# Attention output path: softmax normalisation moved after the value product, with token-major head outputs and an extra PE transpose

A Trainium2 kernel in raw Bass, reviewed for correctness before it was run.

## The reference

~~~python
import jax, jax.numpy as jnp
from jax import lax
import numpy as np
D_MODEL = 1024
BATCH = 1
SEQ = 256
DEPTH = 2
N_A_LAYERS = DEPTH // 2
N_B_LAYERS = DEPTH - N_A_LAYERS
N_DENSE = (DEPTH + 1) // 2
N_MOE = DEPTH // 2
CONV_WIDTH = 3
ATT_GROUPS = ((128, 1), (512, 4), (2048, 16))
N_GROUPS = len(ATT_GROUPS)
HEAD_DIM = 64
HEADS_PER_GROUP = D_MODEL // 128
ATT_WIDTH = HEADS_PER_GROUP * HEAD_DIM
BLK = 128
D_FF = 11 * D_MODEL // 4
N_EXPERTS = 8
TOP_K = 2
D_EXPERT = 7 * D_MODEL // 2
ALPHA = (2.0 * DEPTH) ** 0.25
BETA = (8.0 * DEPTH) ** -0.25
LN_EPS = 1e-5
kernel_name = "hybrid_shortconv_dilatedattn_moe_deepnorm"
def layer_norm(x, g, b):
    xf = x.astype(jnp.float32)
    mu = jnp.mean(xf, axis=-1, keepdims=True)
    var = jnp.mean(jnp.square(xf - mu), axis=-1, keepdims=True)
    y = (xf - mu) * lax.rsqrt(var + LN_EPS) * g.astype(jnp.float32) + b.astype(jnp.float32)
    return y.astype(x.dtype)
def short_conv_mixer(x, w_in, conv_w, w_out):
    S = x.shape[1]
    gate_b, gate_c, u = jnp.split(jnp.einsum('bsd,dc->bsc', x, w_in), 3, axis=-1)
    u = gate_c * u
    up = jnp.pad(u, ((0, 0), (CONV_WIDTH - 1, 0), (0, 0)))
    conv = sum(conv_w[k] * up[:, k:k + S] for k in range(CONV_WIDTH))
    return jnp.einsum('bsc,cd->bsd', gate_b * conv, w_out)
def swiglu(x, w_gate, w_up, w_down):
    h = jax.nn.silu(jnp.einsum('bsd,df->bsf', x, w_gate)) * jnp.einsum('bsd,df->bsf', x, w_up)
    return jnp.einsum('bsf,fd->bsd', h, w_down)
def moe_swiglu(x, w_router, w_gate, w_up, w_down):
    logits = jnp.einsum('bsd,de->bse', x, w_router, preferred_element_type=jnp.float32)
    top_val, top_idx = lax.top_k(logits, TOP_K)
    gates = jax.nn.softmax(top_val, axis=-1)
    combine = jnp.einsum('bsk,bske->bse', gates,
                         jax.nn.one_hot(top_idx, N_EXPERTS, dtype=jnp.float32)).astype(x.dtype)
    out = jnp.zeros_like(x)
    for e in range(N_EXPERTS):
        out = out + combine[..., e:e + 1] * swiglu(x, w_gate[e], w_up[e], w_down[e])
    return out
def residue_blocks(t, d):
    B, S, H, E = t.shape
    L = -(-S // d)
    nblk = -(-L // BLK)
    Lp = nblk * BLK
    t = jnp.pad(t, ((0, 0), (0, d * Lp - S), (0, 0), (0, 0)))
    t = t.reshape(B, Lp, d, H, E).transpose(0, 2, 1, 3, 4)
    return t.reshape(B, d, nblk, BLK, H, E)
def from_residue_blocks(t, S):
    B, d, nblk, blk = t.shape[:4]
    rest = t.shape[4:]
    t = jnp.moveaxis(t.reshape((B, d, nblk * blk) + rest), 1, 2)
    return t.reshape((B, nblk * blk * d) + rest)[:, :S]
def banded(t):
    prev = jnp.pad(t, ((0, 0), (0, 0), (1, 0), (0, 0), (0, 0), (0, 0)))[:, :, :-1]
    return jnp.concatenate([prev, t], axis=3)
def band_mask(nblk, span):
    q = jnp.arange(BLK)[:, None]
    k = jnp.arange(2 * BLK)[None, :]
    dist = BLK + q - k
    n = jnp.arange(nblk)[:, None, None]
    return (dist >= 0) & (dist <= span) & ((n > 0) | (k >= BLK))
def shared_kv(x, kv_w):
    B, S, _ = x.shape
    kv = jnp.einsum('bsd,dc->bsc', x, kv_w).reshape(B, S, N_GROUPS, 2, HEADS_PER_GROUP, HEAD_DIM)
    blocks = []
    for g, (window, d) in enumerate(ATT_GROUPS):
        blocks.append((residue_blocks(kv[:, :, g, 0], d), residue_blocks(kv[:, :, g, 1], d)))
    return tuple(blocks)
def dilated_group_attention(q, k_res, v_res, d, span):
    S = q.shape[1]
    qb = residue_blocks(q, d)
    kb = banded(k_res)
    vb = banded(v_res)
    nblk = qb.shape[2]
    s = jnp.einsum('bdnqhe,bdnkhe->bdnhqk', qb, kb,
                   preferred_element_type=jnp.float32) * (HEAD_DIM ** -0.5)
    s = jnp.where(band_mask(nblk, span)[None, None, :, None], s, -jnp.inf)
    lse = jax.nn.logsumexp(s, axis=-1)
    p = jnp.exp(s - lse[..., None])
    o = jnp.einsum('bdnhqk,bdnkhe->bdnqhe', p.astype(vb.dtype), vb,
                   preferred_element_type=jnp.float32)
    o = from_residue_blocks(o, S)
    lse = from_residue_blocks(jnp.moveaxis(lse, 3, 4), S)
    return o, lse
def dilated_mixer(x, w_q, w_o, kv_blocks):
    B, S, _ = x.shape
    q = jnp.einsum('bsd,dc->bsc', x, w_q).reshape(B, S, N_GROUPS, HEADS_PER_GROUP, HEAD_DIM)
    outs, lses = [], []
    for g, (window, d) in enumerate(ATT_GROUPS):
        k_res, v_res = kv_blocks[g]
        o, lse = dilated_group_attention(q[:, :, g], k_res, v_res, d, window // d)
        outs.append(o)
        lses.append(lse)
    w = jax.nn.softmax(jnp.stack(lses, axis=-1), axis=-1)
    o = jnp.einsum('bshg,bshge->bshe', w, jnp.stack(outs, axis=3))
    o = o.reshape(B, S, ATT_WIDTH).astype(x.dtype)
    return jnp.einsum('bsc,cd->bsd', o, w_o)
def setup_inputs(seed: int = 0) -> dict:
    key = jax.random.key(seed)
    ks = jax.random.split(key, 16)
    D = D_MODEL
    def nrm(k, shape, fan_in, scale=1.0):
        return jax.random.normal(k, shape, jnp.float32) * (scale * fan_in ** -0.5)
    return {
        'x': jax.random.normal(ks[0], (BATCH, SEQ, D), jnp.float32),
        'a_w_in': nrm(ks[1], (N_A_LAYERS, D, 3 * D), D),
        'a_conv': nrm(ks[2], (N_A_LAYERS, CONV_WIDTH, D), CONV_WIDTH),
        'a_w_out': nrm(ks[3], (N_A_LAYERS, D, D), D, BETA),
        'kv_w': nrm(ks[4], (D, N_GROUPS * 2 * ATT_WIDTH), D),
        'b_w_q': nrm(ks[5], (N_B_LAYERS, D, N_GROUPS * ATT_WIDTH), D),
        'b_w_o': nrm(ks[6], (N_B_LAYERS, ATT_WIDTH, D), ATT_WIDTH, BETA),
        'ffn_w_gate': nrm(ks[7], (N_DENSE, D, D_FF), D),
        'ffn_w_up': nrm(ks[8], (N_DENSE, D, D_FF), D),
        'ffn_w_down': nrm(ks[9], (N_DENSE, D_FF, D), D_FF, BETA),
        'moe_w_router': nrm(ks[10], (N_MOE, D, N_EXPERTS), D),
        'moe_w_gate': nrm(ks[11], (N_MOE, N_EXPERTS, D, D_EXPERT), D),
        'moe_w_up': nrm(ks[12], (N_MOE, N_EXPERTS, D, D_EXPERT), D),
        'moe_w_down': nrm(ks[13], (N_MOE, N_EXPERTS, D_EXPERT, D), D_EXPERT, BETA),
        'ln_g': 1.0 + 0.02 * jax.random.normal(ks[14], (DEPTH, 2, D), jnp.float32),
        'ln_b': 0.02 * jax.random.normal(ks[15], (DEPTH, 2, D), jnp.float32),
    }
def reference(x, a_w_in, a_conv, a_w_out, kv_w, b_w_q, b_w_o, ffn_w_gate, ffn_w_up, ffn_w_down,
              moe_w_router, moe_w_gate, moe_w_up, moe_w_down, ln_g, ln_b):
    kv_blocks = None
    for l in range(DEPTH):
        if l < N_A_LAYERS:
            mix = short_conv_mixer(x, a_w_in[l], a_conv[l], a_w_out[l])
        else:
            if kv_blocks is None:
                kv_blocks = shared_kv(x, kv_w)
            j = l - N_A_LAYERS
            mix = dilated_mixer(x, b_w_q[j], b_w_o[j], kv_blocks)
        x = layer_norm(ALPHA * x + mix, ln_g[l, 0], ln_b[l, 0])
        i = l // 2
        if l % 2 == 0:
            ff = swiglu(x, ffn_w_gate[i], ffn_w_up[i], ffn_w_down[i])
        else:
            ff = moe_swiglu(x, moe_w_router[i], moe_w_gate[i], moe_w_up[i], moe_w_down[i])
        x = layer_norm(ALPHA * x + ff, ln_g[l, 1], ln_b[l, 1])
    return x
_drawn_inputs = setup_inputs
def setup_inputs(seed=0):
    import zlib
    import numpy as np
    out = dict(_drawn_inputs(seed))
    spreads = {}
    factors = {}
    for name, (base, spread) in spreads.items():
        noise = np.random.default_rng([zlib.crc32(name.encode()), seed]).standard_normal(out[name].shape)
        drawn = base * np.exp(spread * noise) if base else spread * noise
        out[name] = __import__('jax').numpy.asarray(drawn.astype(out[name].dtype))
    for name, factor in factors.items():
        out[name] = (out[name] * factor).astype(out[name].dtype)
    return out
~~~

## The kernel before

This version passed the check below.

Parts that the change does not touch are left out, as marked.

~~~python
from contextlib import ExitStack
import concourse.bass as bass
from concourse import mybir
F32 = mybir.dt.float32
F32R = mybir.dt.float32r
I32 = mybir.dt.int32
BF16 = mybir.dt.bfloat16
ALU = mybir.AluOpType
ACT = mybir.ActivationFunctionType
AX_X = mybir.AxisListType.X
P = 128
BANK = 512
ITEM = 2048
RAW = 6
SPLIT = 3
FAR = -1.0e30
class Chain:
    def __init__(self, eng, sem):
        self.eng, self.sem, self.n = eng, sem, 0
    def link(self, ins):
        ins.then_inc(self.sem, 1)
        self.n += 1
        self.eng.wait_ge(self.sem, self.n)
def hybrid_trunk(nc, x, a_w_in, a_conv, a_w_out, kv_w, b_w_q, b_w_o, ffn_w_gate, ffn_w_up, ffn_w_down,
                 moe_w_router, moe_w_gate, moe_w_up, moe_w_down, ln_g, ln_b, tables, out):
    _, SEQ, D = x.shape
    DEPTH = ln_g.shape[0]
    ALPHA = (2.0 * DEPTH) ** 0.25
    EPS = 1e-5
    F = ffn_w_gate.shape[2]
    E = moe_w_gate.shape[1]
    FE = moe_w_gate.shape[3]
    CW = a_conv.shape[1]
    AW = b_w_o.shape[1]
    HD = 64
    H = AW // HD
    NG = b_w_q.shape[2] // AW
    TT = SEQ // P
    KD = D // P
    HALF = D // BANK
    CH = 512
    CT = CH // P
    QI = 256
    assert TT == 2 and KD == 8 and HALF == 2 and CW == 3 and H == 8 and NG == 3 and E == 8
    assert KD * QI == ITEM and 2 * D == ITEM
    NCA = D // CH
    NFULL = F // CH
    assert F - NFULL * CH == QI
    NC = FE // CH
    assert NC * CH == FE and NC % 2 == 1
    PER_EXPERT = 6 * NC
    assert PER_EXPERT % (RAW + 1) == 0 and PER_EXPERT % SPLIT == 0 and RAW % SPLIT == 0
    SCALE = HD ** -0.5
    WARM = (10, 10, 14, 14, 5, 10)
    with ExitStack() as ctx:
        def sb(name, shape, dt=F32):
            return ctx.enter_context(nc.sbuf_tensor(name, shape, dt))
        def sem(name):
            return ctx.enter_context(nc.semaphore(name))
        raw = sb("raw", [P, RAW, ITEM])
        wh = sb("wh", [P, SPLIT, ITEM], F32R)
        wl = sb("wl", [P, SPLIT, ITEM], F32R)
        tok = sb("tok", [P, TT, D])
        chh = sb("chh", [P, KD, SEQ], F32R)
        chl = sb("chl", [P, KD, SEQ], F32R)
        parts = sb("parts", [P, 2, ITEM], F32R)
        res = sb("res", [P, TT, D])
        gb = sb("gb", [P, 2, D])
        tab = sb("tab", [P, 9, P])
        NPAR = (8 + CW) * KD
        pcol = sb("pcol", [P, NPAR])
        zero = sb("zero", [P, BANK], BF16)
        ones = sb("ones", [P, P])
        wr = sb("wr", [P, KD, E])
        flag = sb("flag", [P, 1], I32)
        stats = sb("stats", [P, TT, HALF, 6])
        mv = sb("mv", [P, TT, 4])
        soft = sb("soft", [P, 2, 4])
        lg = sb("lg", [P, TT, E])
        pr = sb("pr", [P, TT, E])
        prio = sb("prio", [P, E])
        hot = sb("hot", [P, 2, TT, E])
        top = sb("top", [P, 2, TT])
        pm = sb("pm", [P, TT])
        gate2 = sb("gate2", [P, 4, TT])
        sel = sb("sel", [P, E, TT])
        comb = sb("comb", [P, E, TT])
        rank = sb("rank", [P, E, TT])
        peak = sb("peak", [P, 1])
        arena = sb("arena", [P, 12288])
        cut = [0]
        def view(size, fresh=False):
            if fresh:
                cut[0] = 0
            a = arena[:, cut[0]:cut[0] + size]
            cut[0] += size
# ... lines 97 to 99 left out
        UPAD = SEQ + CW - 1
        gateB = view(CT * SEQ, True).rearrange("p (c t) -> p c t", c=CT)
        gateC = view(CT * SEQ).rearrange("p (c t) -> p c t", c=CT)
        upad = view(CT * UPAD).rearrange("p (c t) -> p c t", c=CT)
        conv = view(CT * SEQ).rearrange("p (c t) -> p c t", c=CT)
        mixh = parts[:, 0, :].rearrange("p (c t) -> p c t", c=KD)
        mixl = parts[:, 1, :].rearrange("p (c t) -> p c t", c=KD)
        chan = view(KD * SEQ, True).rearrange("p (c t) -> p c t", c=KD)
        sgd = view(CT * SEQ)
        hidh = parts[:, 0, :].rearrange("p (c t) -> p c t", t=SEQ)
        hidl = parts[:, 1, :].rearrange("p (c t) -> p c t", t=SEQ)
        NQ = NG * AW // P
        keyT = view(NQ * SEQ, True).rearrange("p (c t) -> p c t", c=NQ)
        qryT = view(NQ * SEQ).rearrange("p (c t) -> p c t", c=NQ)
        val = view(TT * NG * AW).rearrange("p (t n) -> p t n", t=TT)
        mask2 = view(2 * NG * SEQ).rearrange("p (b n) -> p b n", b=2)
        masked = [mask2[:, 0, :], mask2[:, 1, :], res[:, 0, 0:NG * SEQ], res[:, 1, 0:NG * SEQ]]
        probT = view(2 * NG * SEQ).rearrange("p (b n) -> p b n", b=2)
        atth = parts[:, 0, 0:H // 2 * SEQ].rearrange("p (c t) -> p c t", c=H // 2)
        attl = parts[:, 1, 0:H // 2 * SEQ].rearrange("p (c t) -> p c t", c=H // 2)
        view(KD * SEQ, True)
        pick = view(SEQ).rearrange("p (t s) -> p t s", t=TT)
        back = view(SEQ)
        sg = view(2 * CH).rearrange("p (b n) -> p b n", b=2)
        hid = view(CH)
        ye = view(D)
        wsel = view(SEQ).rearrange("p (t s) -> p t s", t=TT)
        raw_more = view(ITEM)
        xeh = parts[:, 0, 0:KD * P].rearrange("p (k s) -> p k s", k=KD)
        xel = parts[:, 1, 0:KD * P].rearrange("p (k s) -> p k s", k=KD)
        hTh = parts[:, 0, KD * P:KD * P + 2 * CH].rearrange("p (b n) -> p b n", b=2)
        hTl = parts[:, 1, KD * P:KD * P + 2 * CH].rearrange("p (b n) -> p b n", b=2)
        masks = tab[:, 0:6, :].rearrange("p (g k) s -> p g k s", k=2)
        ident = tab[:, 6, :]
        tri = tab[:, 7, :]
        slots = tab[:, 8, :]
        ps = ctx.enter_context(nc.psum_tensor("ps", [P, 8, BANK], F32))
        def banks(a, n):
            return ps[:, a:a + n, :].rearrange("p b n -> p (b n)")
# ... lines 139 to 147 left out
        conv_ok = sem("conv_ok")
        rank_ok = sem("rank_ok")
        xT_ps = sem("xT_ps")
        chan_a, chan_d = sem("chan_act"), sem("chan_dve")
        ch_high, ch_low = sem("ch_high"), sem("ch_low")
        gate_sb = sem("gate_sb")
        u_read = sem("u_read")
        mixT_ok = sem("mixT_ok")
        res_ok = sem("res_ok")
        var_ok, dev_ok = sem("var_ok"), sem("dev_ok")
        mix_part = sem("mix_part")
        norm_ok = sem("norm_ok")
        tok_ok = sem("tok_ok")
        silu_ok, hid_ok = sem("silu_ok"), sem("hid_ok")
        kq_ok, v_ok = sem("kq_ok"), sem("v_ok")
        sc_ps = sem("sc_ps")
        max_ok = sem("max_ok")
        exp_ok = sem("exp_ok")
        prob_ok = sem("prob_ok")
        pT_ps, pT_ok = sem("pT_ps"), sem("pT_ok")
        o_ps, o_ok = sem("o_ps"), sem("o_ok")
        log_ps, rank_ps = sem("log_ps"), sem("rank_ps")
        lgap_ok, lexp_ok = sem("lgap_ok"), sem("lexp_ok")
        sel_ok = sem("sel_ok")
        flag_ok = sem("flag_ok")
        pick_ok = sem("pick_ok")
        wsel_ok = sem("wsel_ok")
        wT_ps, wT_ok = sem("wT_ps"), sem("wT_ok")
        acc_ok = sem("acc_ok")
        xe_ps, xe_high, xe_ok = sem("xe_ps"), sem("xe_high"), sem("xe_ok")
        esilu, ehid = sem("esilu"), sem("ehid")
        ht_ps, ht_high, ht_ok = sem("ht_ps"), sem("ht_high"), sem("ht_ok")
        hsplit = sem("hsplit")
        msplit = sem("msplit")
        ye_ok = sem("ye_ok")
        comb_ps, comb_ok = sem("comb_ps"), sem("comb_ok")
        fin_ok, stored = sem("fin_ok"), sem("stored")
        block = ctx.enter_context(nc.Block())
        x_d = x[0].rearrange("(t p) d -> p t d", p=P)
# ... lines 187 to 222 left out
        dense_z = Phase(7)
        qkv_w = Phase(6, NG)
        att_o = Phase(2)
        ORDER = [("gate", 0), ("up", 0)]
# ... lines 227 to 230 left out
        AT = {what: 2 * n for n, what in enumerate(ORDER)}
        @block.sync
        def _(sp):
            def load(phase, k, view_, src, rnd=0):
                first = isinstance(rnd, int) and rnd == 0 and k < phase.ring
                if first and phase.slot(k) == RAW:
                    sp.wait_ge(mix_part, 2 * (HALF * TT - 1) + 1)
                elif not isinstance(rnd, int) or phase.done(k, rnd) >= RAW:
                    sp.wait_ge(low_ok, phase.done(k + 1 - (RAW if first else phase.ring), rnd))
                sp.dma_start(view_(phase.raw(k)), src).then_inc(landed[phase.slot(k)], 16)
            sp.dma_start(tab[:, 6:9, :], tables[6:9].rearrange("n p s -> p n s")).then_inc(tab_in, 16)
            for t in range(TT):
# ... lines 243 to 268 left out
            load(dense_z, 6, as_rows, rows(ffn_w_down[0], NFULL * CH))
            with sp.Fori(0, NG) as g:
                for q in range(2):
                    load(qkv_w, q, as_cols, cols(kv_w, g * (2 * AW) + q * QI), g)
# ... lines 273 to 296 left out
            for t in range(TT):
                for h in range(HALF):
                    d = slice(h * BANK, (h + 1) * BANK)
                    sp.wait_ge(fin_ok, HALF * t + h + 1)
                    sp.dma_start(out_d[:, t, d], res[:, t, d]).then_inc(stored, 16)
            sp.wait_ge(stored, 16 * TT * HALF)
        @block.gpsimd
# ... lines 304 to 323 left out
        def _(pe):
# ... lines 325 to 354 left out
            def tok_rows(phase, places, stationary, start, rnd=0, first=0):
                for q, n in enumerate(places):
                    w = [as_rows(a) for a in piece(phase, n, rnd)]
                    for i in range(2):
                        for t in range(TT):
                            for h in range(HALF):
                                last = rows_part(w, [a[:, first + 2 * q + i, :] for a in stationary], i, t, h,
                                                 start and q == 0 and i == 0, False)
                    last.then_inc(pieces, 1)
            def last_rows(n, phase, places, stationary, start, first=0):
                ws = []
                for t in range(TT):
                    for h in range(HALF):
                        for q, m in enumerate(places):
# ... lines 369 to 372 left out
                            for i in range(2):
                                last = rows_part(ws[q], [a[:, first + 2 * q + i, :] for a in stationary], i, t, h,
                                                 start and q == 0 and i == 0, q == 1 and i == 1)
                            if (t, h) == (TT - 1, HALF - 1):
                                last.then_inc(pieces, 1)
# ... lines 378 to 391 left out
            pe.wait_ge(par_in, 48)
            pe.transpose(ps[:, 0, 0:NPAR], prow[0:NPAR, :], ident[0:NPAR, 0:NPAR]).then_inc(par_t, 1)
            pe.wait_ge(par_done, 1)
            pe.wait_ge(ch_low, 2 * TT)
# ... lines 396 to 438 left out
            def values(q, g):
# ... lines 440 to 445 left out
                last.then_inc(pieces, 1)
            with pe.Fori(0, NG - 1) as g:
                keys_queries(g)
                values(0, g)
                values(1, g)
                pe.wait_ge(kq_ok, g * 2 + 2)
            keys_queries(NG - 1)
            values(0, NG - 1)
            units = [(pair, t, h) for pair in range(H // 2) for t in range(TT) for h in range(2)]
            def scores(n):
                pair, t, h = units[n]
                r = slice(HD * h, HD * h + HD)
                if n >= 2:
                    pe.wait_ge(max_ok, n - 1)
                w = (t + 1) * P
                o = banks(2 * (n % 2), 2).rearrange("p (g k) -> p g k", k=SEQ)
                for g in range(NG):
                    c = g * (AW // P) + pair
                    last = pe.matmul(o[:, g, 0:w], qryT[r, c, t * P:(t + 1) * P], keyT[r, c, 0:w], start=True, stop=True)
                last.then_inc(sc_ps, 1)
            def turn_probs(n):
                pair, t, h = units[n]
                pe.wait_ge(prob_ok, n + 1)
                if n >= 1:
                    pe.wait_ge(pT_ok, n)
                w = t + 1
                for g in range(NG):
                    for k in range(w):
                        m = g * w + k
                        last = pe.transpose(banks(4, 2)[:, m * P:(m + 1) * P], masked[n % 4][:, m * P:(m + 1) * P], ident)
                last.then_inc(pT_ps, 1)
            def outputs(n):
                pair, t, h = units[n]
                pe.wait_ge(pT_ok, n + 1)
                m = n // 2
                if h == 0 and m >= 2:
                    pe.wait_ge(o_ok, m - 1)
                w = t + 1
                for g in range(NG):
                    for k in range(w):
                        j = g * w + k
                        c = g * AW + (2 * pair + h) * HD
                        last = pe.matmul(ps[HD * h:HD * h + HD, 6 + m % 2, 0:P], val[:, k, c:c + HD],
                                         probT[:, n % 2, j * P:(j + 1) * P], start=(j == 0), stop=(j == NG * w - 1))
                last.then_inc(o_ps, 1)
            pe.wait_ge(kq_ok, NG * 2)
            scores(0)
            scores(1)
            values(1, NG - 1)
            pe.wait_ge(v_ok, NG + 1)
            N = len(units)
            for n in range(N + 3):
                if 2 <= n < N:
                    scores(n)
                if 2 <= n < N + 2:
                    turn_probs(n - 2)
                if n >= 3:
                    outputs(n - 3)
            pe.wait_ge(o_ok, H // 2 * TT)
            pe.wait_ge(max_ok, N)
            last_rows(2, att_o, (0, 1), (atth, attl), True)
            keep_warm(WARM[2])
            turn_normalised(2, 1)
            pe.wait_ge(wr_in, 16)
            for t in range(TT):
                pe.wait_ge(chan_d, TT * 3 + t + 1)
                pe.wait_ge(chan_a, TT * 3 + t + 1)
                for k in range(KD):
                    last = pe.matmul(ps[:, 0, t * E:(t + 1) * E], chan[:, k, t * P:(t + 1) * P], wr[:, k, :],
                                     start=(k == 0), stop=(k == KD - 1))
            last.then_inc(log_ps, 1)
            keep_warm(WARM[4])
            pe.wait_ge(sel_ok, 1)
            pe.matmul(ps[:, 1, 0:E], tri, sel[:, :, 0], start=True, stop=True)
            pe.matmul(ps[:, 1, E:2 * E], tri, sel[:, :, 1], start=True, stop=False)
            pe.matmul(ps[:, 1, E:2 * E], ones[:], sel[:, :, 0], start=False, stop=True)
            pe.matmul(ps[:, 1, 2 * E:3 * E], ones[:], sel[:, :, 0], start=True, stop=False)
# ... lines 523 to 530 left out
            def expert(j, final=False):
# ... lines 532 to 538 left out
                def turn_hid(c):
                    pe.wait_ge(ehid, j * NC + c + 1)
                    for i in range(CT):
                        last = pe.transpose(ps[:, 6, i * P:(i + 1) * P], hid[:, i * P:(i + 1) * P], ident)
                    last.then_inc(ht_ps, 1)
                def down(c):
                    pe.wait_ge(ht_ok, j * NC + c + 1)
                    for q in range(2):
                        hi, lo = (as_rows(w) for w in piece(expert_w, AT["down", c] + q, j))
                        for i in range(2):
                            n = 2 * q + i
                            b = slice(n * P, (n + 1) * P)
                            for h in range(HALF):
                                d = slice(h * BANK, (h + 1) * BANK)
                                last = product(ps[:, 4 + h, :], (hTh[:, c % 2, b], hTl[:, c % 2, b]),
                                               (hi[:, i, d], lo[:, i, d]), c == 0 and n == 0, c == NC - 1 and n == CT - 1)
                        last.then_inc(pieces, 1)
                pe.wait_ge(xe_ok, j + 1)
                for c in range(NC):
# ... lines 558 to 565 left out
                    if c == 2:
                        pe.wait_ge(wsel_ok, j + 1)
                        for t in range(TT):
                            last = pe.transpose(ps[:, 7, t * P:(t + 1) * P], wsel[:, t, :], ident)
                        last.then_inc(wT_ps, 1)
                turn_hid(NC - 1)
# ... lines 572 to 603 left out
        def _(act):
            G, B = 0, 4 * KD
# ... lines 606 to 610 left out
            def chan_tile(n, t):
                c = slice(t * P, (t + 1) * P)
                src = ps[:, 3 + 2 * t, :].rearrange("p (k t) -> p k t", t=P)
                act.wait_ge(xT_ps, HALF * (TT * n + t) + 2)
                if n == 0:
                    act.copy(chan[:, 4:8, c], src).then_inc(chan_a, 1)
                else:
                    for k in range(4, 8):
                        m = (n - 1) * KD + k
                        last = act.activation(chan[:, k, c], src[:, k - 4, :], ACT.Identity, scale=pcol[:, G + m:G + m + 1],
                                              bias=pcol[:, B + m:B + m + 1])
                    last.then_inc(chan_a, 1)
                if n < 3:
# ... lines 624 to 629 left out
            def scale_rows(n, t):
# ... lines 631 to 633 left out
                for h in range(HALF):
                    d = slice(h * BANK, (h + 1) * BANK)
                    act.activation(tok[:, t, d], res[:, t, d], ACT.Identity, scale=mv[:, t, 2:3],
                                   bias=mv[:, t, 3:4]).then_inc(norm_ok, 1)
            def normalise(n, phase, k):
                scale_rows(n, 0)
# ... lines 640 to 684 left out
            for k in (5, 6, 7):
                round_piece(dense_z, k)
            normalise(1, dense_z, 8)
            with act.Fori(0, NG) as g:
                round_piece(qkv_w, 2, g)
                round_piece(qkv_w, 3, g)
                act.wait_ge(pieces, qkv_w.done(2, g))
                act.copy(keyT[:, bass.ds(g * CT, CT), :], banks(0, 2).rearrange("p (c t) -> p c t", c=CT)).then_inc(kq_ok, 1)
                round_piece(qkv_w, 4, g)
                round_piece(qkv_w, 5, g)
                act.wait_ge(pieces, qkv_w.done(4, g))
                act.copy(qryT[:, bass.ds(g * CT, CT), :], banks(2, 2).rearrange("p (c t) -> p c t", c=CT)).then_inc(kq_ok, 1)
                round_piece(qkv_w, 6, g)
                round_piece(qkv_w, 7, g)
            def exp_unit(n):
                w = NG * ((n // 2 % 2) + 1) * P
                act.wait_ge(max_ok, n + 1)
                act.activation(masked[n % 4][:, 0:w], masked[n % 4][:, 0:w], ACT.Exp, scale=SCALE,
                               bias=soft[:, n % 2, 1:2], accum_out=soft[:, n % 2, 2:3]).then_inc(exp_ok, 1)
            def copy_probs(n):
                w = NG * ((n // 2 % 2) + 1) * P
                act.wait_ge(pT_ps, n + 1)
                if n >= 2:
                    act.wait_ge(o_ps, n - 1)
                act.copy(probT[:, n % 2, 0:w], banks(4, 2)[:, 0:w]).then_inc(pT_ok, 1)
            for n in range(TT * H + 2):
                if n < TT * H:
                    exp_unit(n)
                if n >= 2:
                    copy_probs(n - 2)
            round_piece(expert_w, 0)
            normalise(2, expert_w, 1)
            round_piece(expert_w, 2)
            act.wait_ge(lgap_ok, 1)
            act.activation(gate2[:, 1, :], gate2[:, 0, :], ACT.Exp).then_inc(lexp_ok, 1)
            def round_xe(n):
                act.wait_ge(xe_ps, n)
                act.copy(xeh, banks(2, 2).rearrange("p (k s) -> p k s", k=KD)).then_inc(xe_high, 1)
            def expert(j, final=False):
                for n in range(3, PER_EXPERT):
                    part, c = ORDER[n // 2]
                    if n == AT["gate", 1]:
                        silu(j, 0)
                    if part == "down" and c < NC - 1 and n % 2 == 0:
                        silu(j, c + 1)
                        round_hid(j, c)
# ... lines 731 to 768 left out
        def _(dve):
            chain = Chain(dve, dve_steps)
            G, B, C = 0, 4 * KD, 8 * KD
            def rest_piece(phase, k, rnd=0):
# ... lines 773 to 776 left out
            def chan_tile(n, t):
                c = slice(t * P, (t + 1) * P)
                src = ps[:, 2 + 2 * t, :].rearrange("p (k t) -> p k t", t=P)
                dve.wait_ge(xT_ps, HALF * (TT * n + t) + 1)
                if n == 0:
                    dve.tensor_copy(chan[:, 0:4, c], src).then_inc(chan_d, 1)
                else:
                    for k in range(4):
                        m = (n - 1) * KD + k
                        last = dve.tensor_scalar(chan[:, k, c], src[:, k, :], pcol[:, G + m:G + m + 1],
                                                 pcol[:, B + m:B + m + 1], ALU.mult, ALU.add)
                    last.then_inc(chan_d, 1)
                for m, half in enumerate((slice(4, 8), slice(0, 4)) if n < 3 else ()):
# ... lines 790 to 794 left out
            def half_rows(t, h):
                return dve.bn_stats(stats[:, t, h, :], res[:, t, h * BANK:(h + 1) * BANK])
            def variance(t, last):
                chain.link(last)
                chain.link(dve.bn_aggr(mv[:, t, 0:2], stats[:, t, :, :]))
                dve.tensor_scalar(mv[:, t, 1:2], mv[:, t, 1:2], EPS, None, ALU.add).then_inc(var_ok, 1)
            def scales(n, t):
                dve.wait_ge(dev_ok, TT * n + t + 1)
                chain.link(dve.reciprocal(mv[:, t, 2:3], mv[:, t, 2:3]))
                dve.tensor_scalar(mv[:, t, 3:4], mv[:, t, 0:1], mv[:, t, 2:3], -1.0, ALU.mult, ALU.mult).then_inc(res_ok, 1)
            def residual(n, done):
                if n:
                    dve.wait_ge(tok_ok, 2 * n)
                for t in range(TT):
                    for h in range(HALF):
# ... lines 810 to 813 left out
                        d = slice(h * BANK, (h + 1) * BANK)
                        chain.link(dve.scalar_tensor_tensor(out=res[:, t, d], in0=tok[:, t, d], scalar=ALPHA,
                                                            in1=ps[:, 4 + 2 * t + h, :], op0=ALU.mult, op1=ALU.add))
                        last = half_rows(t, h)
                    variance(t, last)
# ... lines 819 to 825 left out
            dve.tensor_copy(pcol[:], ps[:, 0, 0:NPAR]).then_inc(par_done, 1)
            dve.memset(soft[:], 0.0).then_inc(v_ok, 1)
            for k in range(3):
                rest_piece(conv_w, k)
            def taps(w, i, c):
                return pcol[:, bass.ds(i * CT + (C + w * KD + c), 1)]
            with dve.Fori(0, NCA) as i:
# ... lines 833 to 836 left out
                dve.tensor_tensor(upad[:, :, CW - 1:], banks(2, 2).rearrange("p (c t) -> p c t", c=CT), gateC,
                                  ALU.mult).then_inc(u_read, 1)
                dve.wait_ge(u_read, i + 1)
                for c in range(CT):
                    last = dve.tensor_scalar(conv[:, c, :], upad[:, c, 0:SEQ], taps(0, i, c), None, ALU.mult)
                last.then_inc(conv_ok, 1)
                rest_piece(conv_w, 8, i)
                for w in range(1, CW):
                    dve.wait_ge(conv_ok, i * CW + w)
                    for c in range(CT):
                        last = dve.scalar_tensor_tensor(out=conv[:, c, :], in0=upad[:, c, w:w + SEQ], scalar=taps(w, i, c),
                                                        in1=conv[:, c, :], op0=ALU.mult, op1=ALU.add)
                    last.then_inc(conv_ok, 1)
                dve.wait_ge(conv_ok, i * CW + CW)
                dve.tensor_tensor(conv, conv, gateB, ALU.mult).then_inc(msplit, 1)
                dve.wait_ge(msplit, i * 2 + 1)
                dve.tensor_copy(mixh[:, bass.ds(i * CT, CT), :], conv).then_inc(msplit, 1)
# ... lines 854 to 860 left out
            def hidden(i, w, done, at=0):
                dve.wait_ge(silu_ok, i + 1)
                dve.wait_ge(pieces, done)
                flat = [a.rearrange("p c t -> p (c t)")[:, at:at + w] for a in (hidh, hidl)]
                dve.tensor_tensor(sgd[:, 0:w], banks(2, 2)[:, 0:w], sgd[:, 0:w], ALU.mult).then_inc(hsplit, 1)
                dve.wait_ge(hsplit, i * 2 + 1)
                dve.tensor_copy(flat[0], sgd[:, 0:w]).then_inc(hsplit, 1)
# ... lines 868 to 887 left out
            def keep_values(g):
                dve.wait_ge(pieces, qkv_w.done(6, g))
                dve.tensor_copy(val[:, :, bass.ds(g * AW, AW)], ps[:, 4:4 + TT, :]).then_inc(v_ok, 1)
            with dve.Fori(0, NG - 1) as g:
                for k in range(2, 8):
                    rest_piece(qkv_w, k, g)
                keep_values(g)
            for k in range(2, 8):
                rest_piece(qkv_w, k, NG - 1)
            def maximum(n):
                t = n // 2 % 2
                w = (t + 1) * P
                dve.wait_ge(sc_ps, n + 1)
                if n >= 4:
                    dve.wait_ge(pT_ps, n - 3)
                src = banks(2 * (n % 2), 2)[:, 0:NG * SEQ].rearrange("p (g k) -> p g k", g=NG)[:, :, 0:w]
                m = (masks if t else masks[:, :, 1:2, :]).rearrange("p g k s -> p g (k s)") if t else masks[:, :, 1, :]
                dst = masked[n % 4][:, 0:NG * w].rearrange("p (g k) -> p g k", g=NG)
                chain.link(dve.tensor_tensor_reduce(out=dst, in0=src, in1=m, scale=1.0, scalar=-3.0e38,
                                                    op0=ALU.add, op1=ALU.max, accum_out=soft[:, n % 2, 0:1]))
                dve.tensor_scalar(soft[:, n % 2, 1:2], soft[:, n % 2, 0:1], -SCALE, None, ALU.mult).then_inc(max_ok, 1)
            def divide(n):
                w = NG * ((n // 2 % 2) + 1) * P
                dve.wait_ge(exp_ok, n + 1)
                chain.link(dve.reciprocal(soft[:, n % 2, 3:4], soft[:, n % 2, 2:3]))
                dve.tensor_scalar(masked[n % 4][:, 0:w], masked[n % 4][:, 0:w], soft[:, n % 2, 3:4], None,
                                  ALU.mult).then_inc(prob_ok, 1)
            def keep_outputs(m):
                dve.wait_ge(o_ps, 2 * m + 2)
                t = m % TT
                c = slice(t * P, (t + 1) * P)
                src = ps[:, 6 + m % 2, 0:P]
                chain.link(dve.tensor_copy(atth[:, m // TT, c], src))
                dve.tensor_tensor(attl[:, m // TT, c], src, atth[:, m // TT, c].bitcast(F32), ALU.subtract).then_inc(o_ok, 1)
            N = H * TT
            dve.wait_ge(mask_in, 16)
            maximum(0)
            maximum(1)
            keep_values(NG - 1)
            for n in range(N + 4):
                if 2 <= n < N:
                    maximum(n)
                if 1 <= n <= N:
                    divide(n - 1)
                if n >= 4 and (n - 4) % 2 == 1:
                    keep_outputs((n - 4) // 2)
            rest_piece(expert_w, 0)
            residual(2, att_o.done(2))
            dve.wait_ge(log_ps, 1)
            dve.tensor_copy(lg[:], ps[:, 0, 0:TT * E].rearrange("p (t e) -> p t e", t=TT))
            chain.link(dve.tensor_scalar(prio[:], slots[:, 0:E], -1.0, float(P), ALU.mult, ALU.add))
            for choice in range(2):
                chain.link(dve.tensor_reduce(top[:, choice, :], lg[:], AX_X, ALU.max))
                for t in range(TT):
                    last = dve.scalar_tensor_tensor(out=pr[:, t, :], in0=lg[:, t, :], scalar=top[:, choice, t:t + 1],
                                                    in1=prio[:], op0=ALU.is_equal, op1=ALU.mult)
                chain.link(last)
                chain.link(dve.tensor_reduce(pm[:], pr[:], AX_X, ALU.max))
                for t in range(TT):
                    last = dve.tensor_scalar(hot[:, choice, t, :], pr[:, t, :], pm[:, t:t + 1], None, ALU.is_equal)
                chain.link(last)
                if choice == 0:
                    chain.link(dve.scalar_tensor_tensor(out=lg[:], in0=hot[:, 0, :, :], scalar=-3.0e38, in1=lg[:],
                                                        op0=ALU.mult, op1=ALU.add))
            dve.tensor_tensor(gate2[:, 0, :], top[:, 1, :], top[:, 0, :], ALU.subtract).then_inc(lgap_ok, 1)
            dve.tensor_tensor(sel[:, :, :], hot[:, 0, :, :].rearrange("p t e -> p e t"),
                              hot[:, 1, :, :].rearrange("p t e -> p e t"), ALU.add).then_inc(sel_ok, 1)
            dve.wait_ge(lexp_ok, 1)
            chain.link(dve.tensor_scalar(gate2[:, 3, :], gate2[:, 1, :], 1.0, None, ALU.add))
            chain.link(dve.reciprocal(gate2[:, 2, :], gate2[:, 3, :]))
            chain.link(dve.tensor_tensor(gate2[:, 3, :], gate2[:, 1, :], gate2[:, 2, :], ALU.mult))
            for t in range(TT):
                last = dve.tensor_scalar(comb[:, :, t], hot[:, 0, t, :], gate2[:, 2, t:t + 1], None, ALU.mult)
            chain.link(last)
            for t in range(TT):
                dve.scalar_tensor_tensor(out=comb[:, :, t], in0=hot[:, 1, t, :], scalar=gate2[:, 3, t:t + 1],
                                         in1=comb[:, :, t], op0=ALU.mult, op1=ALU.add)
            dve.wait_ge(rank_ps, 1)
            chain.link(dve.tensor_copy(rank[:, :, :], ps[:, 1, 0:TT * E].rearrange("p (t e) -> p e t", t=TT)))
            def picker(dst, e, values, done):
                for t in range(TT):
                    last = dve.tensor_scalar(dst[:, t, :], slots, rank[:, bass.ds(e, 1), t], values[:, bass.ds(e, 1), t],
                                             ALU.is_equal, ALU.mult)
                last.then_inc(done, 1)
            picker(pick, 0, sel, pick_ok)
            chain.link(dve.tensor_reduce(peak[:], ps[:, 1, 2 * E:3 * E], AX_X, ALU.max))
            chain.link(dve.tensor_scalar(flag[:], peak[:], float(P), None, ALU.is_gt))
            dve.wait_ge(tok_ok, 2 * 3)
            dve.tensor_scalar(res[:], tok[:], ALPHA, None, ALU.mult).then_inc(comb_ok, 1)
            dve.engine_nop().then_inc(flag_ok, 1)
            rest_piece(expert_w, 1)
# ... lines 979 to 982 left out
            def expert(j, e, final=False):
# ... lines 984 to 987 left out
                def hidden(c):
                    dve.wait_ge(esilu, j * NC + c + 1)
                    dve.wait_ge(pieces, expert_w.done(AT["up", c] + 2, j))
                    dve.tensor_tensor(hid, ps[:, 2 * (c % 2) + 1, :], sg[:, c % 2, :], ALU.mult).then_inc(ehid, 1)
                for n in range(3, PER_EXPERT):
                    part, c = ORDER[n // 2]
                    if n == 3:
                        picker(wsel, e, comb, wsel_ok)
                        if not final:
                            picker(pick, e + 1, sel, pick_ok)
                    if n % 2 == 0 and part == "down" and c < NC - 1:
                        rest_hid(c)
                    for h in range(NC):
                        if n == AT["up", h] + 4:
                            hidden(h)
                    if final and n == PER_EXPERT - 1:
                        rest_hid(NC - 1)
                    rest_piece(expert_w, n, j)
# ... lines 1006 to 1014 left out
                for t in range(TT):
                    dve.wait_ge(comb_ps, j * 2 + t + 1)
                    dve.tensor_tensor(res[:, t, :], banks(2 * t, 2), res[:, t, :], ALU.add).then_inc(comb_ok, 1)
                dve.wait_ge(comb_ok, j * 2 + 3)
                if not final:
# ... lines 1020 to 1026 left out
            with dve.If(over > 0):
                dve.tensor_scalar(rank[:], rank[:], -float(P), None, ALU.add).then_inc(rank_ok, 1)
                dve.wait_ge(rank_ok, 1)
                picker(pick, 0, sel, pick_ok)
# ... lines 1031 to 1038 left out
            for t in range(TT):
# ... lines 1040 to 1042 left out
                dve.wait_ge(gb_in, 32 * 4)
                chain.link(dve.scalar_tensor_tensor(out=res[:, t, :], in0=res[:, t, :], scalar=mv[:, t, 0:1],
                                                    in1=gb[:, 0, :], op0=ALU.subtract, op1=ALU.mult))
                dve.wait_ge(dev_ok, TT * 3 + t + 1)
                chain.link(dve.reciprocal(mv[:, t, 2:3], mv[:, t, 2:3]))
                for h in range(HALF):
                    d = slice(h * BANK, (h + 1) * BANK)
                    dve.scalar_tensor_tensor(out=res[:, t, d], in0=res[:, t, d], scalar=mv[:, t, 2:3], in1=gb[:, 1, d],
                                             op0=ALU.mult, op1=ALU.add).then_inc(fin_ok, 1)
def launch_tables(P, window_spans):
    import numpy as np
# ... lines 1054 to 1065 left out
_INS = ['x', 'a_w_in', 'a_conv', 'a_w_out', 'kv_w', 'b_w_q', 'b_w_o', 'ffn_w_gate', 'ffn_w_up', 'ffn_w_down',
        'moe_w_router', 'moe_w_gate', 'moe_w_up', 'moe_w_down', 'ln_g', 'ln_b']
def kernel(**inputs):
# ... lines 1069 to 1074 left out
    for name in _INS:
        a = _np.ascontiguousarray(inputs[name])
        arrays[f"in_{name}_dram"] = a
        args.append(nc.dram_tensor(f"in_{name}_dram", a.shape, _mybir.dt.from_np(a.dtype), kind="ExternalInput").ap())
    tables = launch_tables(128, ((128, 1), (128, 4), (128, 16)))
    arrays["tables_dram"] = tables
    args.append(nc.dram_tensor("tables_dram", tables.shape, _mybir.dt.float32, kind="ExternalInput").ap())
    args.append(nc.dram_tensor("out_0_dram", inputs["x"].shape, _mybir.dt.float32, kind="ExternalOutput").ap())
# ... lines 1083 to 1086 left out
~~~

## The change

The change takes the softmax division off the path between the exponential and the probability transpose. PE now transposes the unnormalised exponentials as soon as ACT has produced them. The value product is turned round so that queries lie on partitions, and DVE applies the reciprocal row sum to a 64-column head output instead of up to 768 probabilities. A pair of heads is gathered in spare columns of `res`, transposed once by PE and split into `atth` and `attl`; `soft` grows to eight slots because the reciprocal now lives longer.

~~~diff
--- before.py
+++ after.py
@@ -74,9 +74,9 @@
         wr = sb("wr", [P, KD, E])
         flag = sb("flag", [P, 1], I32)
         stats = sb("stats", [P, TT, HALF, 6])
         mv = sb("mv", [P, TT, 4])
-        soft = sb("soft", [P, 2, 4])
+        soft = sb("soft", [P, 8, 4])
         lg = sb("lg", [P, TT, E])
         pr = sb("pr", [P, TT, E])
         prio = sb("prio", [P, E])
         hot = sb("hot", [P, 2, TT, E])
@@ -116,8 +116,9 @@
         masked = [mask2[:, 0, :], mask2[:, 1, :], res[:, 0, 0:NG * SEQ], res[:, 1, 0:NG * SEQ]]
         probT = view(2 * NG * SEQ).rearrange("p (b n) -> p b n", b=2)
         atth = parts[:, 0, 0:H // 2 * SEQ].rearrange("p (c t) -> p c t", c=H // 2)
         attl = parts[:, 1, 0:H // 2 * SEQ].rearrange("p (c t) -> p c t", c=H // 2)
+        heads2 = res[:, 0:2, NG * SEQ:NG * SEQ + P]
         view(KD * SEQ, True)
         pick = view(SEQ).rearrange("p (t s) -> p t s", t=TT)
         back = view(SEQ)
         sg = view(2 * CH).rearrange("p (b n) -> p b n", b=2)
@@ -162,11 +163,11 @@
         kq_ok, v_ok = sem("kq_ok"), sem("v_ok")
         sc_ps = sem("sc_ps")
         max_ok = sem("max_ok")
         exp_ok = sem("exp_ok")
-        prob_ok = sem("prob_ok")
         pT_ps, pT_ok = sem("pT_ps"), sem("pT_ok")
-        o_ps, o_ok = sem("o_ps"), sem("o_ok")
+        o_ps, heads_ok = sem("o_ps"), sem("heads_ok")
+        oT_ps, o_ok = sem("oT_ps"), sem("o_ok")
         log_ps, rank_ps = sem("log_ps"), sem("rank_ps")
         lgap_ok, lexp_ok = sem("lgap_ok"), sem("lexp_ok")
         sel_ok = sem("sel_ok")
         flag_ok = sem("flag_ok")
@@ -464,9 +465,9 @@
                     last = pe.matmul(o[:, g, 0:w], qryT[r, c, t * P:(t + 1) * P], keyT[r, c, 0:w], start=True, stop=True)
                 last.then_inc(sc_ps, 1)
             def turn_probs(n):
                 pair, t, h = units[n]
-                pe.wait_ge(prob_ok, n + 1)
+                pe.wait_ge(exp_ok, n + 1)
                 if n >= 1:
                     pe.wait_ge(pT_ok, n)
                 w = t + 1
                 for g in range(NG):
@@ -478,30 +479,38 @@
                 pair, t, h = units[n]
                 pe.wait_ge(pT_ok, n + 1)
                 m = n // 2
                 if h == 0 and m >= 2:
-                    pe.wait_ge(o_ok, m - 1)
+                    pe.wait_ge(heads_ok, 2 * m - 2)
                 w = t + 1
+                o = m % 2 * P + h * HD
                 for g in range(NG):
                     for k in range(w):
                         j = g * w + k
                         c = g * AW + (2 * pair + h) * HD
-                        last = pe.matmul(ps[HD * h:HD * h + HD, 6 + m % 2, 0:P], val[:, k, c:c + HD],
-                                         probT[:, n % 2, j * P:(j + 1) * P], start=(j == 0), stop=(j == NG * w - 1))
+                        last = pe.matmul(ps[:, 6, o:o + HD], probT[:, n % 2, j * P:(j + 1) * P], val[:, k, c:c + HD],
+                                         start=(j == 0), stop=(j == NG * w - 1))
                 last.then_inc(o_ps, 1)
+            def turn_outputs(m):
+                pe.wait_ge(heads_ok, 2 * m + 2)
+                if m >= 2:
+                    pe.wait_ge(o_ok, m - 1)
+                pe.transpose(ps[:, 7, m % 2 * P:(m % 2 + 1) * P], heads2[:, m % 2, :], ident).then_inc(oT_ps, 1)
             pe.wait_ge(kq_ok, NG * 2)
             scores(0)
             scores(1)
             values(1, NG - 1)
             pe.wait_ge(v_ok, NG + 1)
             N = len(units)
-            for n in range(N + 3):
+            for n in range(N + 4):
                 if 2 <= n < N:
                     scores(n)
                 if 2 <= n < N + 2:
                     turn_probs(n - 2)
-                if n >= 3:
+                if 3 <= n < N + 3:
                     outputs(n - 3)
+                if n >= 5 and n % 2 == 1:
+                    turn_outputs((n - 5) // 2)
             pe.wait_ge(o_ok, H // 2 * TT)
             pe.wait_ge(max_ok, N)
             last_rows(2, att_o, (0, 1), (atth, attl), True)
             keep_warm(WARM[2])
@@ -699,9 +708,9 @@
             def exp_unit(n):
                 w = NG * ((n // 2 % 2) + 1) * P
                 act.wait_ge(max_ok, n + 1)
                 act.activation(masked[n % 4][:, 0:w], masked[n % 4][:, 0:w], ACT.Exp, scale=SCALE,
-                               bias=soft[:, n % 2, 1:2], accum_out=soft[:, n % 2, 2:3]).then_inc(exp_ok, 1)
+                               bias=soft[:, n % 8, 1:2], accum_out=soft[:, n % 8, 2:3]).then_inc(exp_ok, 1)
             def copy_probs(n):
                 w = NG * ((n // 2 % 2) + 1) * P
                 act.wait_ge(pT_ps, n + 1)
                 if n >= 2:
@@ -903,35 +912,41 @@
                 src = banks(2 * (n % 2), 2)[:, 0:NG * SEQ].rearrange("p (g k) -> p g k", g=NG)[:, :, 0:w]
                 m = (masks if t else masks[:, :, 1:2, :]).rearrange("p g k s -> p g (k s)") if t else masks[:, :, 1, :]
                 dst = masked[n % 4][:, 0:NG * w].rearrange("p (g k) -> p g k", g=NG)
                 chain.link(dve.tensor_tensor_reduce(out=dst, in0=src, in1=m, scale=1.0, scalar=-3.0e38,
-                                                    op0=ALU.add, op1=ALU.max, accum_out=soft[:, n % 2, 0:1]))
-                dve.tensor_scalar(soft[:, n % 2, 1:2], soft[:, n % 2, 0:1], -SCALE, None, ALU.mult).then_inc(max_ok, 1)
+                                                    op0=ALU.add, op1=ALU.max, accum_out=soft[:, n % 8, 0:1]))
+                dve.tensor_scalar(soft[:, n % 8, 1:2], soft[:, n % 8, 0:1], -SCALE, None, ALU.mult).then_inc(max_ok, 1)
+            def inverse(n):
+                dve.wait_ge(exp_ok, n + 1)
+                chain.link(dve.reciprocal(soft[:, n % 8, 3:4], soft[:, n % 8, 2:3]))
             def divide(n):
-                w = NG * ((n // 2 % 2) + 1) * P
-                dve.wait_ge(exp_ok, n + 1)
-                chain.link(dve.reciprocal(soft[:, n % 2, 3:4], soft[:, n % 2, 2:3]))
-                dve.tensor_scalar(masked[n % 4][:, 0:w], masked[n % 4][:, 0:w], soft[:, n % 2, 3:4], None,
-                                  ALU.mult).then_inc(prob_ok, 1)
+                m, h = n // 2, n % 2
+                dve.wait_ge(o_ps, n + 1)
+                if h == 0 and m >= 2:
+                    dve.wait_ge(oT_ps, m - 1)
+                dve.tensor_scalar(heads2[:, m % 2, h * HD:(h + 1) * HD], ps[:, 6, m % 2 * P + h * HD:m % 2 * P + (h + 1) * HD],
+                                  soft[:, n % 8, 3:4], None, ALU.mult).then_inc(heads_ok, 1)
             def keep_outputs(m):
-                dve.wait_ge(o_ps, 2 * m + 2)
+                dve.wait_ge(oT_ps, m + 1)
                 t = m % TT
                 c = slice(t * P, (t + 1) * P)
-                src = ps[:, 6 + m % 2, 0:P]
+                src = ps[:, 7, m % 2 * P:(m % 2 + 1) * P]
                 chain.link(dve.tensor_copy(atth[:, m // TT, c], src))
                 dve.tensor_tensor(attl[:, m // TT, c], src, atth[:, m // TT, c].bitcast(F32), ALU.subtract).then_inc(o_ok, 1)
             N = H * TT
             dve.wait_ge(mask_in, 16)
             maximum(0)
             maximum(1)
             keep_values(NG - 1)
-            for n in range(N + 4):
+            for n in range(N + 5):
                 if 2 <= n < N:
                     maximum(n)
                 if 1 <= n <= N:
-                    divide(n - 1)
-                if n >= 4 and (n - 4) % 2 == 1:
-                    keep_outputs((n - 4) // 2)
+                    inverse(n - 1)
+                if 4 <= n < N + 4:
+                    divide(n - 4)
+                if n >= 6 and n % 2 == 0:
+                    keep_outputs((n - 6) // 2)
             rest_piece(expert_w, 0)
             residual(2, att_o.done(2))
             dve.wait_ge(log_ps, 1)
             dve.tensor_copy(lg[:], ps[:, 0, 0:TT * E].rearrange("p (t e) -> p t e", t=TT))
~~~

## The check

The check is the build for the chip, then a run in the instruction-level simulator with its race detector on. The run must end, and the outputs must be finite and agree with the reference within bounds. The ways it can end:

A. it passes
B. a data race: two accesses to the same memory (SBUF, PSUM or DRAM) that nothing orders, a PSUM bank conflict among them
C. a semaphore race: a wait that different increments can meet, or an increment or clear that is not ordered with a wait and can change what the wait sees
D. deadlock or hang: instructions wait on each other for ever, whether the build finds the cycle, the simulator stops, or the run times out
E. NaN or inf turns up in an output or on the way
F. wrong values: finite, but they differ from the reference by more than the check allows
G. a read of memory that was never written or still holds another tile's data, or an access out of bounds
H. the build refuses the kernel: no space, an operand or instruction that the hardware rules do not allow, or a check of the builder such as low-precision accumulation
I. the chip stops the program with an error

## The review, before the run

**Shapes and values.** `outputs` computes probT.T @ val, with 128 queries on partitions and 64 columns. The four slots `o = m % 2 * P + h * HD` cover columns 0 to 255 of bank 6. Transposing `heads2[:, m % 2, :]` gives channel h*64+e by token, the layout `atth[:, m // TT, c]` held before. One maximum and one sum span all three groups, so dividing late is algebraically the same. The row maximum contributes exp(0), so the sum is at least 1. Safe.

**`masked`.** ACT finishes it, PE waits `exp_ok, n + 1`, and `maximum(n)` waits `pT_ps, n - 3`, so slot n-4 has been transposed. Safe.

**`heads2`.** It is columns 768 to 895 of `res`; `masked[2]` and `masked[3]` end at 768. DVE reuses a slot after `oT_ps, m - 1`, and PE reads after `heads_ok, 2 * m + 2`. `residual(2)` overwrites it only after `oT_ps` has reached 8. Safe.

**`soft`.** The reciprocal of unit n is read three trips later, and its slot returns after eight units. The reciprocal is chained before `divide`. Safe.

**Counts.** PE runs n = 0..19: 16 `outputs` and 8 `turn_outputs`, the last at n = 19 with m = 7. DVE runs n = 0..20: 16 `inverse`, 16 `divide`, 8 `keep_outputs`. `o_ok` reaches 8, as `last_rows` needs.

**Deadlock.** `turn_outputs(0)` at PE trip 5 needs `divide(1)` at DVE trip 5. That needs scores(5), earlier in PE trip 5, and outputs(1) from PE trip 4. Later trips repeat this with slack. No cycle.

**Space.** `soft` adds 96 bytes per partition. The visible tensors total about 212,350 bytes against about 208 KiB: tight, but they fit.

**PSUM accumulation.** Each bank 6 group issues its matmuls consecutively. A later `start` clears only bits, so finished neighbours keep their data.

**Bank 7.** `turn_outputs(m)` waits for `divide(2m+1)` in DVE trip 2m+5. `keep_outputs(m-1)` ran in DVE trip 2m+4, so the read precedes the next write. Safe.

**Bank 6, least trusted.** The old code alternated banks with `6 + m % 2`, so DVE read one bank while PE filled the other. Now every unit writes `ps[:, 6, o:o + HD]` on all 128 partitions, and `divide` reads the same bank on the same partitions.

The only direct guard is `pe.wait_ge(heads_ok, 2 * m - 2)`, for h == 0. It protects the column slot, not the bank. Take outputs(4), with m = 2: it waits for `heads_ok` ≥ 2, so only divide(0) and divide(1) are known done. divide(3) needs `o_ps` ≥ 4, already met once outputs(3) ends, and may read columns 192 to 255 while outputs(4) writes columns 0 to 63.

Other semaphores do not close this:
- scores(7) needs max_ok 6, which DVE reaches in trip 5.
- pT_ok 5 comes from copy_probs(4), after exp_unit(6), which needs max_ok 7 from DVE trip 6.
- divide(2) follows that maximum in trip 6, and divide(3) is in trip 7. Neither is ordered before outputs(4).

For odd k, the preceding `turn_outputs` orders only divides up to k-2, so divide(k-1) still floats against outputs(k).

The Trainium skill's PSUM page says a TensorE write and a VectorE read of one bank and quadrant collide even at disjoint columns, and that guarding must be by bank. The visible PSUM handoffs elsewhere use separate banks or wait for the read. A column-level detector, or one needing real overlap in time, would let this through, since the ACT copy and the next transpose often separate the two.

A 0.26, B 0.66, C 0.01, D 0.02, E 0.01, F 0.01, G 0.01, H 0.01, I 0.01

Forecast: B

## The result

The version failed with a data race.

~~~text
PsumBankConflict: PSUM bank conflict (core 0): DVE READ(ps) and the earlier PE WRITE(ps) both use PSUM bank 6, partitions 0-31, and nothing orders them: the earlier instruction is PE instruction #3018 and engine DVE is only synchronized with PE instructions through #3009. Two engines may not access one 2048-byte PSUM bank within the same 32-partition quadrant at the same time, reads included and whether or not their bytes overlap (here partitions 0-127 on PE and 0-127 on DVE): the bank is one single-ported RAM per partition and the hardware does not arbitrate. On trn2 the NEFF runs to completion and NRT reports TRAINIUM_NC_ERROR_TYPE_PSUM_COLLISION (NRT_EXEC_COMPLETED_WITH_ERR, code 1004), a colliding read can return corrupted data and a colliding Activation or DVE write is mostly dropped; measured for every pairing of a PE write, an Activation read or write and a DVE read or write in one block, clean across quadrants and across banks. Order the two with a semaphore wait, or put them on different banks. (neuron-cc's scheduler fences such pairs, in a pass concourse does not run; Tile serializes the accesses to each PSUM bank.)
Prior Instruction I-2813 :  PE Matmult out=[dt.float32@ps_set+3136:[[4096, 128], [1, 64]]] in=[dt.float32@arena_set+7232:[[12288, 128], [1, 64]], dt.float32@arena_set+11776:[[12288, 128], [1, 128]]] start_tensor_calc=False stop_tensor_calc=True tile_size=(128, 128) tile_position=(0, 0)  update:S[o_ps]++1
Current Instruction I-9038 : DVE TensorScalarPtr wait:S[o_ps]>=1 out=[dt.float32@res_set+768:[[2048, 128], [1, 64]]] in=[dt.float32@ps_set+3072:[[4096, 128], [1, 64]], dt.float32@soft_set+3:[[32, 128], [1, 1]]] op0=AluOpType.mult reverse0=False op1=AluOpType.bypass reverse1=False apply_transpose=False is_tensor_scalar_addr=False is_scalar_tensor_tensor=False is_tensor_tensor_scan=False negate_second_output=False  update:S[heads_ok]++1
~~~

## The repair

A later version passed the same check. Against the failing version:

~~~diff
--- before.py
+++ after.py
@@ -474,33 +474,30 @@
                     for k in range(w):
                         m = g * w + k
                         last = pe.transpose(banks(4, 2)[:, m * P:(m + 1) * P], masked[n % 4][:, m * P:(m + 1) * P], ident)
                 last.then_inc(pT_ps, 1)
             def outputs(n):
                 pair, t, h = units[n]
                 pe.wait_ge(pT_ok, n + 1)
                 m = n // 2
                 if h == 0 and m >= 2:
-                    pe.wait_ge(heads_ok, 2 * m - 2)
+                    pe.wait_ge(o_ok, m - 1)
                 w = t + 1
-                o = m % 2 * P + h * HD
                 for g in range(NG):
                     for k in range(w):
                         j = g * w + k
                         c = g * AW + (2 * pair + h) * HD
-                        last = pe.matmul(ps[:, 6, o:o + HD], probT[:, n % 2, j * P:(j + 1) * P], val[:, k, c:c + HD],
+                        last = pe.matmul(ps[:, 6 + m % 2, h * HD:(h + 1) * HD], probT[:, n % 2, j * P:(j + 1) * P], val[:, k, c:c + HD],
                                          start=(j == 0), stop=(j == NG * w - 1))
                 last.then_inc(o_ps, 1)
             def turn_outputs(m):
-                pe.wait_ge(heads_ok, 2 * m + 2)
-                if m >= 2:
-                    pe.wait_ge(o_ok, m - 1)
-                pe.transpose(ps[:, 7, m % 2 * P:(m % 2 + 1) * P], heads2[:, m % 2, :], ident).then_inc(oT_ps, 1)
+                pe.wait_ge(heads_ok, m + 1)
+                pe.transpose(ps[:, 6 + m % 2, P:2 * P], heads2[:, m % 2, :], ident).then_inc(oT_ps, 1)
             pe.wait_ge(kq_ok, NG * 2)
             scores(0)
             scores(1)
             values(1, NG - 1)
             pe.wait_ge(v_ok, NG + 1)
             N = len(units)
             for n in range(N + 4):
                 if 2 <= n < N:
                     scores(n)
@@ -912,44 +909,44 @@
                 src = banks(2 * (n % 2), 2)[:, 0:NG * SEQ].rearrange("p (g k) -> p g k", g=NG)[:, :, 0:w]
                 m = (masks if t else masks[:, :, 1:2, :]).rearrange("p g k s -> p g (k s)") if t else masks[:, :, 1, :]
                 dst = masked[n % 4][:, 0:NG * w].rearrange("p (g k) -> p g k", g=NG)
                 chain.link(dve.tensor_tensor_reduce(out=dst, in0=src, in1=m, scale=1.0, scalar=-3.0e38,
                                                     op0=ALU.add, op1=ALU.max, accum_out=soft[:, n % 8, 0:1]))
                 dve.tensor_scalar(soft[:, n % 8, 1:2], soft[:, n % 8, 0:1], -SCALE, None, ALU.mult).then_inc(max_ok, 1)
             def inverse(n):
                 dve.wait_ge(exp_ok, n + 1)
                 chain.link(dve.reciprocal(soft[:, n % 8, 3:4], soft[:, n % 8, 2:3]))
-            def divide(n):
-                m, h = n // 2, n % 2
-                dve.wait_ge(o_ps, n + 1)
-                if h == 0 and m >= 2:
-                    dve.wait_ge(oT_ps, m - 1)
-                dve.tensor_scalar(heads2[:, m % 2, h * HD:(h + 1) * HD], ps[:, 6, m % 2 * P + h * HD:m % 2 * P + (h + 1) * HD],
-                                  soft[:, n % 8, 3:4], None, ALU.mult).then_inc(heads_ok, 1)
+            def divide(m):
+                dve.wait_ge(o_ps, 2 * m + 2)
+                for h in range(2):
+                    c = slice(h * HD, (h + 1) * HD)
+                    last = dve.tensor_scalar(heads2[:, m % 2, c], ps[:, 6 + m % 2, c], soft[:, (2 * m + h) % 8, 3:4],
+                                             None, ALU.mult)
+                last.then_inc(heads_ok, 1)
             def keep_outputs(m):
                 dve.wait_ge(oT_ps, m + 1)
                 t = m % TT
                 c = slice(t * P, (t + 1) * P)
-                src = ps[:, 7, m % 2 * P:(m % 2 + 1) * P]
+                src = ps[:, 6 + m % 2, P:2 * P]
                 chain.link(dve.tensor_copy(atth[:, m // TT, c], src))
                 dve.tensor_tensor(attl[:, m // TT, c], src, atth[:, m // TT, c].bitcast(F32), ALU.subtract).then_inc(o_ok, 1)
             N = H * TT
             dve.wait_ge(mask_in, 16)
             maximum(0)
             maximum(1)
             keep_values(NG - 1)
             for n in range(N + 5):
                 if 2 <= n < N:
                     maximum(n)
                 if 1 <= n <= N:
                     inverse(n - 1)
-                if 4 <= n < N + 4:
-                    divide(n - 4)
+                if n >= 5 and n % 2 == 1:
+                    divide((n - 5) // 2)
                 if n >= 6 and n % 2 == 0:
                     keep_outputs((n - 6) // 2)
             rest_piece(expert_w, 0)
             residual(2, att_o.done(2))
             dve.wait_ge(log_ps, 1)
             dve.tensor_copy(lg[:], ps[:, 0, 0:TT * E].rearrange("p (t e) -> p t e", t=TT))
             chain.link(dve.tensor_scalar(prio[:], slots[:, 0:E], -1.0, float(P), ALU.mult, ALU.add))
             for choice in range(2):
                 chain.link(dve.tensor_reduce(top[:, choice, :], lg[:], AX_X, ALU.max))
~~~

## Which parts matter

Each of these was run through the same check:

- the repair without its part at lines 483 to 485 (from `pe.wait_ge(heads_ok, 2 * m - 2)`) of the failing version: deadlocked ("DeadlockException: Deadlock detected! / simulate(): machine quiescent with 46 timeline(s) still parked — deadlock: /   core 0 I-233: parked on SemWait { wait: SyncWait { sync_type: semaphore, id: 134, ant_name: Some("mix_part"), wait_mode: sem_ge_imm, wait_value: Some(7), wait_reg: None }, receive_overhead_ns: 0 }")
- the repair without its part at lines 494 to 497 (from `pe.wait_ge(heads_ok, 2 * m + 2)`) of the failing version: deadlocked ("DeadlockException: Deadlock detected! / simulate(): machine quiescent with 23 timeline(s) still parked — deadlock: /   core 0 I-233: parked on SemWait { wait: SyncWait { sync_type: semaphore, id: 134, ant_name: Some("mix_part"), wait_mode: sem_ge_imm, wait_value: Some(7), wait_reg: None }, receive_overhead_ns: 0 }")
- the repair without its part at lines 945 to 946 (from `if 4 <= n < N + 4:`) of the failing version: deadlocked ("DeadlockException: Deadlock detected! / simulate(): machine quiescent with 39 timeline(s) still parked — deadlock: /   core 0 I-233: parked on SemWait { wait: SyncWait { sync_type: semaphore, id: 134, ant_name: Some("mix_part"), wait_mode: sem_ge_imm, wait_value: Some(7), wait_reg: None }, receive_overhead_ns: 0 }")
- only the part of the repair at lines 490 to 490 (from `last = pe.matmul(ps[:, 6, o:o + HD], probT[:, n % 2, j * P:(j + 1) * P`) of the failing version: failed with a data race, as before
- only the part of the repair at lines 494 to 497 (from `pe.wait_ge(heads_ok, 2 * m + 2)`) of the failing version: failed with a data race, as before
- only the part of the repair at lines 921 to 927 (from `def divide(n):`) of the failing version: failed with a data race, as before

## Why

**The fault.** `outputs` writes every head of every pair into one bank, `ps[:, 6, o:o + HD]`, and `divide` reads that bank per head, after `dve.wait_ge(o_ps, n + 1)`. PE goes on to the next head without waiting for that read. The only wait on `divide` inside `outputs`, `pe.wait_ge(heads_ok, 2 * m - 2)`, covers reuse of the column slots of m-2 and is skipped when h is 1 or m is below 2.

**The pair in the message.** The DVE instruction waits `S[o_ps]>=1`, reads `ps_set+3072` (bank 6, column 0) and takes `soft_set+3`. It is divide(0). The PE matmul writes `ps_set+3136`, column 64 of bank 6. Its `val` operand at arena 7232 is 6144 + 1088, so k = 0, g = 2, pair 0, h = 1. Its `probT` operand at 11776 is 10752 + 768 + 256, so slot 1, j = 2. It is the last matmul of outputs(1).

**Why nothing orders them.** In DVE trip 4, maximum(4) waits for scores(4); then comes divide(0). In PE trip 4, scores(4) is followed by six transposes of turn_probs(2) and three matmuls of outputs(1). That is nine, the distance from #3009 to #3018. In the other direction, the waits before outputs(1) reach back through ACT only to maximum(3), in DVE trip 3, and outputs(1) itself has no `heads_ok` wait.

**What the repair does.** It makes one chain per bank. `dve.wait_ge(o_ps, 2 * m + 2)` holds the division until both heads are written. `ps[:, 6 + m % 2, h * HD:(h + 1) * HD]` sends the next m to the other bank. The transpose goes into the same bank after `pe.wait_ge(heads_ok, m + 1)`, and `keep_outputs` reads after `oT_ps`. `pe.wait_ge(o_ok, m - 1)` then brings PE back only after keep_outputs(m-2). This is real ordering, so it cures the fault.

**The runs of parts.**
- The bank change alone still races: both heads of m = 0 stay in bank 6.
- The new `turn_outputs` alone still races: it touches neither access.
- The new `divide` alone still races. That run's message is not printed; by the code, divide(0) is then ordered after outputs(1), but outputs(2) writes bank 6 with no wait that orders it after divide(0).

**The deadlocks.** They come from changed counting: `divide` now runs, and `heads_ok` rises, once per m and not once per head.
- Old wait in `outputs`: outputs(6), PE trip 9, wants `heads_ok` 4, from divide(3). That needs `o_ps` 8, from outputs(7) in PE trip 10, behind the waiter.
- Old `turn_outputs`: turn_outputs(0), PE trip 5, wants `heads_ok` 2, from divide(1). That needs outputs(3), PE trip 6, behind the waiter.
- Old call schedule: divide(2), DVE trip 6, wants `o_ps` 6, from outputs(5) in PE trip 8. PE stops earlier, at outputs(4) in trip 7, which wants `o_ok` 1 from keep_outputs(0), behind divide(2) in DVE trip 6.

The printed deadlock text shows one parked instruction, I-233 on `mix_part` at 7, which fits SP's wait in `load`; these cycles are counted from the code.

**Not settled.** Those three runs show that waits and counts must change together, not that each part removes a race. Bank 7 was already ordered in the failing version by this reading; the repair uses that bank for odd m. The larger `soft` and `inverse` stay in the repair and have nothing to do with the fault. The turned product stays too, although it is what puts both heads on the same 128 partitions of the bank, where the old product kept them on partitions 0-63 and 64-127.

## On a chip

It can do harm on a chip: the Trainium skill's PSUM page reports that a TensorE write and a VectorE read of one bank and quadrant at the same time, even at disjoint columns, raise `PSUM_COLLISION` (status 1004) and mostly give the reader wrong data, which here would go into `heads2`. Whether outputs(1) and divide(0) would really overlap in time is not shown.

## The review in hindsight

The review forecast B and named bank 6. The step that decided it was "It protects the column slot, not the bank", followed by tracing the other semaphores through ACT to see whether they ordered the reads.

The worked pair was a later one. It took outputs(4) against divide(3), while the tool stopped at outputs(1) against divide(0). The sentence "For odd k, the preceding `turn_outputs` orders only divides up to k-2" covers k = 1 in its conclusion. But no `turn_outputs` precedes outputs(1), since the first is in PE trip 5. The condition `if h == 0 and m >= 2:` shows that unit 1 has no `heads_ok` wait at all, the simplest case to work.

The 0.26 on A rested on "A column-level detector, or one needing real overlap in time, would let this through". The tool's message shows neither limit: it speaks of the bank "whether or not their bytes overlap" and of missing order.

## What to carry to other kernels

When a change packs results that used to alternate between PSUM banks into column slots of one bank, recheck every wait by bank and quadrant: a slot-reuse wait does not order a VectorE read against a TensorE write in the neighbouring columns. Work the first units by hand, because guards such as `m >= 2` skip them. When a semaphore changes from one count per head to one per pair, change every wait on it and the schedule of its producer together; each of the three runs that left one of these parts out of the repair deadlocked.
